# A change to a kernel

A Trainium2 kernel in Tile. Each change is traced through the code before it is run; then its result is given, and at the end why.

## The inputs

From the reference program:

~~~python
D_MODEL = 2048
BATCH = 1
SEQ = 256
DEPTH = 1
DEC_BATCH = 8
DEC_SEQ = 8
PAST_LEN = 2048
PAGE_SIZE = 128
RET_WIDTH = D_MODEL // 2
SGU_WIDTH = D_MODEL - RET_WIDTH
RET_HEADS = 8
RET_DK = RET_WIDTH // RET_HEADS
RET_DV = RET_WIDTH // RET_HEADS
SGU_GROUPS = 8
SGU_CH = SGU_WIDTH // SGU_GROUPS
CHUNK = 128
D_FF = 4 * D_MODEL
IN_WIDTH = 4 * RET_WIDTH + 2 * SGU_WIDTH
ROPE_THETA = 10000.0
EPS = 1e-6
kernel_name = "hybrid_retention_sgu_decoder_step"
_drawn_inputs = setup_inputs
def setup_inputs(seed: int = 0) -> dict:
    key = jax.random.key(seed)
    ks = jax.random.split(key, 24)
    f32 = jnp.float32
    nrm = lambda k, shape, s: jax.random.normal(k, shape, f32) * s
    return {
        "x_prompt": nrm(ks[0], (BATCH, SEQ, D_MODEL), 1.0),
        "x_sample": nrm(ks[1], (DEC_BATCH, DEC_SEQ, D_MODEL), 1.0),
        "state_ret": nrm(ks[2], (DEPTH, DEC_BATCH, RET_HEADS, RET_DK, RET_DV), 0.1),
        "c_prompt": nrm(ks[3], (BATCH, D_MODEL), 1.0),
        "c_sample": nrm(ks[4], (DEC_BATCH, D_MODEL), 1.0),
        "w_ada": nrm(ks[5], (DEPTH, D_MODEL, 6 * D_MODEL), D_MODEL ** -0.5),
        "b_ada": nrm(ks[6], (DEPTH, 6 * D_MODEL), 0.02),
        "g_pre_mix": 1.0 + nrm(ks[7], (DEPTH, D_MODEL), 0.02),
        "g_post_mix": 1.0 + nrm(ks[8], (DEPTH, D_MODEL), 0.02),
        "g_pre_ffn": 1.0 + nrm(ks[9], (DEPTH, D_MODEL), 0.02),
        "g_post_ffn": 1.0 + nrm(ks[10], (DEPTH, D_MODEL), 0.02),
        "w_in": nrm(ks[11], (DEPTH, D_MODEL, IN_WIDTH), D_MODEL ** -0.5),
        "w_s": nrm(ks[12], (DEPTH, SGU_GROUPS, CHUNK, CHUNK), 0.5 * CHUNK ** -0.5),
        "b_s": 1.0 + nrm(ks[13], (DEPTH, SGU_GROUPS, CHUNK), 0.02),
        "ln_g": 1.0 + nrm(ks[14], (DEPTH, SGU_WIDTH), 0.02),
        "ln_b": nrm(ks[15], (DEPTH, SGU_WIDTH), 0.02),
        "w_o": nrm(ks[16], (DEPTH, RET_WIDTH + SGU_WIDTH, D_MODEL), (RET_WIDTH + SGU_WIDTH) ** -0.5),
        "w_ff1": nrm(ks[17], (DEPTH, D_MODEL, D_FF), D_MODEL ** -0.5),
        "w_ff2": nrm(ks[18], (DEPTH, D_FF, D_MODEL), D_FF ** -0.5),
    }
def setup_inputs(seed=0):
    import zlib
    import numpy as np
    out = dict(_drawn_inputs(seed))
    spreads = {}
    factors = {'g_post_mix': 15.0,
     'g_pre_ffn': 54.34,
     'g_post_ffn': 81.103,
     'b_s': 61.833,
     'ln_g': 24.243,
     'ln_b': 23.996}
    for name, (base, spread) in spreads.items():
        noise = np.random.default_rng([zlib.crc32(name.encode()), seed]).standard_normal(out[name].shape)
        drawn = base * np.exp(spread * noise) if base else spread * noise
        out[name] = __import__('jax').numpy.asarray(drawn.astype(out[name].dtype))
    for name, factor in factors.items():
        out[name] = (out[name] * factor).astype(out[name].dtype)
    return out
~~~

## The kernel

This version passes the check below.

~~~python
from contextlib import ExitStack
import numpy as np
import concourse.bass as bass
from concourse import mybir
from concourse._compat import with_exitstack
F32 = mybir.dt.float32
F32R = mybir.dt.float32r
AF = mybir.ActivationFunctionType
ALU = mybir.AluOpType
P = 128
D = 2048
KB = D // P
TP = 256
NB = 8
NS = 8
TS = NB * NS
T = TP + TS
H = 8
DK = 128
PAST = 2048
FF = 4 * D
NC_FF = 4
EPS = 1e-6
NSLOT = 104
NRAW = 4
NHALF = 3
EXTRA_LAST = 16
EXTRA_G = 1
EXTRA_O = 1
GATE_AT = 17
WL_POOL = 3
NPOOL = 4
NY_G = 4
CHUNKS = [1, 1, 2, 4, 8]
N_ORDER = [40 + i for i in range(8)]
for _h in range(8):
    N_ORDER += [_h, 8 + _h, 16 + _h]
U_ORDER = [32 + i for i in range(8)]
U_EARLY = True
if U_EARLY:
    N_ORDER += U_ORDER
    G_ORDER = [24 + i for i in range(8)]
else:
    G_ORDER = U_ORDER + [24 + i for i in range(8)]
ZT = len(N_ORDER)
def _per_piece(ci):
    return 8 if ci == 0 else 16 // CHUNKS[ci]
def _w_in_pieces():
    out, k0 = [], 0
    for ci, kc in enumerate(CHUNKS):
        nt = _per_piece(ci)
        for q in range(0, ZT, nt):
            out.append((list(range(k0, k0 + kc)), N_ORDER[q : q + nt]))
        k0 += kc
    return out + [(list(range(KB)), [t]) for t in G_ORDER]
def _ada_groups():
    pre, k0 = [], 0
    for kc in CHUNKS:
        if kc == 1:
            pre.append([KB + k0, k0])
        else:
            pre += [[KB + k, KB + k + 1, k, k + 1] for k in range(k0, k0 + kc, 2)]
        k0 += kc
    gt1 = [[2 * KB + 4 * q + j for j in range(4)] for q in range(4)]
    ffn = [[4 * KB + k, 4 * KB + k + 1, 3 * KB + k, 3 * KB + k + 1] for k in range(0, KB, 2)]
    gt2 = [[5 * KB + 4 * q + j for j in range(4)] for q in range(4)]
    return pre, gt1, ffn, gt2
@with_exitstack
def hybrid_step(ctx: ExitStack, tc, A, O):
    nc = tc.nc
    slots = ctx.enter_context(tc.tile_pool(name="slots", bufs=NSLOT))
    wp = ctx.enter_context(tc.tile_pool(name="wp", bufs=2))
    cp = ctx.enter_context(tc.tile_pool(name="cp", bufs=1))
    tp = ctx.enter_context(tc.tile_pool(name="tp", bufs=4))
    ps_acc = ctx.enter_context(tc.tile_pool(name="ps_acc", bufs=4, space=bass.MemoryType.PSUM))
    ps_ada = ctx.enter_context(tc.tile_pool(name="ps_ada", bufs=1, space=bass.MemoryType.PSUM))
    ps_sm = ctx.enter_context(tc.tile_pool(name="ps_sm", bufs=3, space=bass.MemoryType.PSUM))
    uid = [0]
    def nm(s):
        uid[0] += 1
        return f"{s}_{uid[0]}"
    def slot(s="z", dt=F32, shape=(P, T)):
        return slots.tile(list(shape), dt, tag="slot", name=nm(s))
    def small(s="sm"):
        return ps_sm.tile([P, 512], F32, tag="sm", name=nm(s))
    V, S, G, PE = nc.vector, nc.scalar, nc.gpsimd, nc.tensor
    def tt(out, a, b, op, eng=None):
        (eng or V).tensor_tensor(out=out, in0=a, in1=b, op=op)
    def sam(t):
        return t[:, TP:T].rearrange("p (b s) -> p b s", b=NB)
    def smod(m, f):
        return m[:, f, 1:9].unsqueeze(2).broadcast_to([P, NB, NS])
    eps = cp.tile([P, 1], F32, name="eps")
    V.memset(eps, EPS)
    cT = cp.tile([P, KB, 9], F32, name="cT")
    S.dma_start(cT, A["c"])
    csil = cp.tile([P, KB, 32], F32, name="csil")
    V.memset(csil, 0.0)
    S.activation(csil[:, :, 0:9], cT, AF.Silu)
    warm = cp.tile([P, 1], F32, name="warm")
    S.activation(warm, csil[:, 0, 0:1], AF.Abs_reciprocal_sqrt, bias=eps)
    vec = cp.tile([P, 160], F32, name="vec")
    S.dma_start(vec, A["vec"])
    cst = cp.tile([P, A["cst"].shape[1]], F32, name="cst")
    S.dma_start(cst, A["cst"])
    ident = cst[:, 0:128]
    ones = cst[:, 128:256]
    sel = cst[:, 384:416]
    sdec = cst[:, 272:288]
    crs = cst[:, 288:352].rearrange("p (h s) -> p h s", h=H)
    bm = cst[:, 352:384].rearrange("p (q b) -> p q b", q=4)
    bada = vec[:, 0:96]
    gvec = [vec[:, 96 + 16 * i : 112 + 16 * i] for i in range(4)]
    b1 = cp.tile([P, 96], F32, name="b1")
    V.tensor_scalar_add(b1, bada, 1.0)
    A1, SH1, G1, A2, SH2, G2 = [
        cp.tile([P, KB, 9], F32, name=n) for n in ("A1", "SH1", "G1", "A2", "SH2", "G2")
    ]
    mods = [SH1, A1, G1, SH2, A2, G2]
    def rsqrt_(out, var, n):
        y, a = [slot("rq") if n == T else tp.tile([P, n], F32, tag=f"rq{n}", name=nm("rq")) for _ in range(2)]
        S.activation(y, var, AF.Abs_reciprocal_sqrt, bias=eps)
        V.scalar_tensor_tensor(out=a, in0=y, scalar=-0.5, in1=y, op0=ALU.mult, op1=ALU.mult)
        V.scalar_tensor_tensor(out=a, in0=var, scalar=EPS, in1=a, op0=ALU.add, op1=ALU.mult)
        V.scalar_tensor_tensor(out=out, in0=a, scalar=1.5, in1=y, op0=ALU.add, op1=ALU.mult)
    def mean_part(pm, q, first, last):
        PE.matmul(pm[:, :T], ones, q, start=first, stop=last)
    def mean_rsqrt(parts, pm=None):
        if pm is None:
            pm = small("pm")
            for i, q in enumerate(parts):
                mean_part(pm, q, i == 0, i == len(parts) - 1)
        r = slot("r")
        rsqrt_(r, pm[:, :T], T)
        return r
    ada_piece = [0]
    def ada_group(feats):
        ncol = P * len(feats)
        nk = 2048 // ncol
        acc = None
        for pc in range(KB // nk):
            w = wp.tile([P, 2048], F32, tag="raw", bufs=NRAW, name=nm("adaw"))
            nc.sync.dma_start(w, A["w_ada"][ada_piece[0]])
            ada_piece[0] += 1
            if acc is None:
                acc = ps_ada.tile([P, 512], F32, tag="ada", name=nm("ada"))
            for k in range(nk):
                kb = pc * nk + k
                j = kb % 4
                PE.matmul(
                    acc[32 * j : 32 * j + 32, :ncol],
                    csil[:, kb, :],
                    w[:, k * ncol : (k + 1) * ncol],
                    start=kb < 4,
                    stop=kb >= KB - 4,
                    tile_position=(0, 32 * j),
                )
            if pc == KB // nk - 1:
                nf = len(feats)
                part = wp.tile([P, 512], F32, tag="part", name=nm("part"))
                V.transpose(part[:, :ncol], acc[:, :ncol])
                pv = part[:, :ncol].rearrange("p (i q r) -> p i q r", i=nf, q=4)
                pt = small("adaT")
                for q in range(4):
                    PE.matmul(pt[32 * q : 32 * q + 32, : 9 * nf], sel, pv[:, :, q, 0:9], start=True, stop=True, tile_position=(0, 32 * q))
                for i, f in enumerate(feats):
                    six, kb = f // KB, f % KB
                    src = pt[:, 9 * i : 9 * i + 9]
                    dst = mods[six][:, kb, :]
                    if six in (0, 3):
                        V.tensor_scalar(dst, src, bada[:, f : f + 1], None, op0=ALU.add)
                    else:
                        sc = (b1 if six in (1, 4) else bada)[:, f : f + 1]
                        gi = {1: 0, 2: 1, 4: 2, 5: 3}[six]
                        V.tensor_scalar(dst, src, sc, gvec[gi][:, kb : kb + 1], op0=ALU.add, op1=ALU.mult)
            yield
    def ada_seq(groups):
        for g in groups:
            yield from ada_group(g)
    def steps(it, n):
        for _ in range(n):
            next(it, None)
    def load_w(src, ncol=KB, eng=None):
        w = wp.tile([P, 2048], F32, tag="raw", bufs=NRAW, name=nm("raw"))
        nc.sync.dma_start(w[:, : P * ncol], src)
        blocks = []
        for c0 in range(0, ncol, 8):
            n = P * min(8, ncol - c0)
            wh = wp.tile([P, 1024], F32R, tag="wh", bufs=NHALF, name=nm("wh"))
            wl = wp.tile([P, 1024], F32R, tag="wl", bufs=NHALF, name=nm("wl"))
            r = w[:, P * c0 : P * c0 + n]
            S.copy(wh[:, :n], r)
            tt(wl[:, :n], r, wh[:, :n].bitcast(F32), ALU.subtract, eng)
            for i in range(0, n, P):
                blocks.append((wh[:, i : i + P], wl[:, i : i + P]))
        return blocks
    def mm3(acc, w, a, start, stop):
        wh, wl = w
        ah, al = a
        PE.matmul(acc[:, :T], wh, ah, start=start, stop=False)
        PE.matmul(acc[:, :T], wh, al, start=False, stop=False)
        PE.matmul(acc[:, :T], wl, ah, start=False, stop=stop)
    def new_acc():
        return ps_acc.tile([P, 512], F32, tag="acc", name=nm("acc"))
    def split(src, eng=None):
        hi, lo = slot("hi", F32R), slot("lo", F32R)
        S.copy(hi, src)
        tt(lo, src, hi.bitcast(F32), ALU.subtract, eng)
        return hi, lo
    def modulate(xt, r, Am, Sm, f, eng=None):
        t = slot("mt")
        V.scalar_tensor_tensor(out=t[:, :TP], in0=xt[:, :TP], scalar=Am[:, f, 0:1], in1=r[:, :TP], op0=ALU.mult, op1=ALU.mult)
        eng = eng or G
        tt(t[:, TP:], xt[:, TP:], r[:, TP:], ALU.mult, eng)
        tt(sam(t), sam(t), smod(Am, f), ALU.mult, eng)
        tt(sam(t), sam(t), smod(Sm, f), ALU.add, eng)
        hi, lo = slot("hi", F32R), slot("lo", F32R)
        S.activation(hi[:, :TP], t[:, :TP], AF.Identity, bias=Sm[:, f, 0:1])
        S.copy(hi[:, TP:], t[:, TP:])
        hb = hi.bitcast(F32)
        V.scalar_tensor_tensor(out=lo[:, :TP], in0=t[:, :TP], scalar=Sm[:, f, 0:1], in1=hb[:, :TP], op0=ALU.add, op1=ALU.subtract)
        tt(lo[:, TP:], t[:, TP:], hb[:, TP:], ALU.subtract)
        return hi, lo
    k0s = [sum(CHUNKS[:i]) for i in range(len(CHUNKS))]
    g_pre, g_gt1, g_ffn, g_gt2 = _ada_groups()
    ada_a, ada_b = ada_seq(g_pre), ada_seq(g_gt1 + g_ffn)
    ada_c = ada_seq(g_gt2)
    x = [slot("x") for _ in range(KB)]
    for i in range(KB):
        (G if i % 3 == 2 else nc.sync).dma_start(x[i], A["x"][i])
    sqx = []
    for i in range(KB):
        sq = slot("sq")
        if i % 2 == 0:
            S.activation(sq, x[i], AF.Square)
            sqx.append(sq)
        else:
            tt(sq, x[i], x[i], ALU.mult)
            tt(sqx[-1], sqx[-1], sq, ALU.add)
            if i % 4 == 3:
                tt(sqx[-2], sqx[-2], sqx[-1], ALU.add)
                sqx.pop()
    r1 = mean_rsqrt(sqx)
    steps(ada_a, 2 * CHUNKS[0])
    gateT = [None] * 8
    rope = {}
    sg = {}
    def sgu_loads():
        def ld(n, cols, src, rows=P):
            t = slot(n)
            nc.sync.dma_start(t[:rows, :cols], src)
            return t
        sg["lng"] = [ld("lng", 256, A["ln_g"][j].partition_broadcast(P)) for j in range(4)]
        sg["lnb"] = [ld("lnb", 256, A["ln_b"][j].partition_broadcast(P)) for j in range(4)]
        sg["tri"] = ld("tri", 192, A["tri"])
        sg["ws"] = [ld("ws", 256, A["w_s"][j]) for j in range(4)]
        sg["wss"] = [ld("wss", 256, A["w_ss"][j], TS) for j in range(2)]
        sg["bs"] = [ld("bs", 256, A["b_s"][j].partition_broadcast(P)) for j in range(4)]
        for n in ("cos", "sin"):
            rope[n] = ld(n, T, A[n])
    def sgu(vs):
        lng, lnb, tri = sg["lng"], sg["lnb"], sg["tri"]
        for j in range(4):
            w = sg["ws"][j][:, :256].rearrange("p (g t) -> p g t", g=2)
            tt(w, w, tri[:, :P].unsqueeze(1).broadcast_to([P, 2, P]), ALU.mult, G)
        for j in range(2):
            w = sg["wss"][j][:TS, :256].rearrange("p (g t) -> p g t", g=4)
            tt(w, w, tri[:TS, P : P + TS].unsqueeze(1).broadcast_to([TS, 4, TS]), ALU.mult, G)
        for j in range(8):
            S.activation(vs[j], vs[j], AF.Gelu_apprx_tanh)
        rows = [P, P, TS]
        gv = [[slot("gv") for _ in range(4)] for _ in range(3)]
        st = [tp.tile([P, 4, 6], F32, tag="st", name=nm("st")) for _ in range(3)]
        mv = cp.tile([P, 3, 2], F32, name="sgu_mv")
        V.memset(mv, 1.0)
        rs = cp.tile([P, 3], F32, name="sgu_rs")
        for t in range(3):
            n = rows[t]
            for j in range(4):
                pt = small("gvT")
                for e in range(2):
                    PE.transpose(pt[:n, P * e : P * (e + 1)], vs[2 * j + e][:, P * t : P * t + n], ident)
                S.copy(gv[t][j][:n, :256], pt[:n, :256])
                V.bn_stats(st[t][:n, j, :], gv[t][j][:n, :256])
            V.bn_aggr(mv[:n, t, :], st[t][:n])
        rsqrt_(rs, mv[:, :, 1], 3)
        for t in (2, 0, 1):
            n = rows[t]
            for j in range(4):
                g = gv[t][j][:n, :256]
                V.tensor_scalar(g, g, mv[:n, t, 0:1], rs[:n, t : t + 1], op0=ALU.subtract, op1=ALU.mult)
                tt(g, g, lng[j][:n, :256], ALU.mult, G)
                tt(g, g, lnb[j][:n, :256], ALU.add, G)
                if t == 2:
                    nc.sync.dma_start(O["v"][j], g)
        sg["gv"] = gv
    def sgu_gate():
        gv = sg.pop("gv")
        for j in range(4):
            ws, wss, bs = sg["ws"][j], sg["wss"][j // 2], sg["bs"][j]
            for e in range(2):
                pg = small("gate")
                cs = slice(P * e, P * (e + 1))
                for t in range(2):
                    PE.matmul(pg[:, P * t : P * (t + 1)], gv[t][j][:, cs], ws[:, cs], start=True, stop=True)
                PE.matmul(pg[:, TP:T], gv[2][j][:TS, cs], wss[:TS, TS * (2 * (j % 2) + e) : TS * (2 * (j % 2) + e + 1)], start=True, stop=True)
                gt = slot("gate")
                tt(gt[:, :TP].rearrange("p (c t) -> p c t", c=2), pg[:, :TP].rearrange("p (c t) -> p c t", c=2),
                   bs[:, cs].unsqueeze(1).broadcast_to([P, 2, P]), ALU.add)
                tt(sam(gt), pg[:, TP:T].rearrange("p (b s) -> p b s", b=NB),
                   bs[:, P * e : P * e + NS].unsqueeze(1).broadcast_to([P, NB, NS]), ALU.add)
                gateT[2 * j + e] = gt
    def rot(q):
        sw = slot("sw")
        S.copy(sw[0:64, :], q[64:128, :])
        S.copy(sw[64:128, :], q[0:64, :])
        tt(q, q, rope["cos"], ALU.mult)
        tt(sw, sw, rope["sin"], ALU.mult)
        tt(q, q, sw, ALU.add)
    oT = [None] * 8
    q_pad = [cp.tile([P, 272], F32, name=f"q_pad{i}") for i in range(2)]
    s_pad = [cp.tile([P, P], F32, name=f"s_pad{i}") for i in range(2)]
    for t in q_pad + s_pad:
        G.memset(t, 0.0)
    def ijs(a):
        return a.rearrange("p (i j s) -> p i j s", i=2, j=4)
    def rows_ijs(a):
        return a.rearrange("p (j c) -> p j c", j=4)[:, :, 0:16].rearrange("p j (i s) -> p i j s", i=2)
    def ret_pair(qkv, pr, o, mv):
        kts, vts = slot("kts"), slot("vts")
        os_ = slot("os")
        s0s, qs = [], []
        for e in range(2):
            h = 2 * pr + e
            q, k, v = qkv[e]
            rot(q)
            rot(k)
            s0 = [slot("s0") for _ in range(4)]
            for i in range(4):
                nc.sync.dma_start(s0[i][:, :256], A["s0"][h, i])
            dm = slot("dm")
            nc.sync.dma_start(dm, A["dmask"][h])
            rw = slice(64 * e, 64 * e + 64)
            c0 = TP if e == 0 else TP - 64
            nr = 64 if e == 0 else 128
            pv = small("pv")
            for t in range(2):
                PE.transpose(pv[:, P * t : P * (t + 1)], v[:, P * t : P * (t + 1)], ident)
            PE.transpose(pv[:nr, 256:384], v[:, c0:T], ident)
            vt = slot("vt")
            V.tensor_copy(vt[:, :256], pv[:, :256])
            V.tensor_copy(vts[rw, :128], pv[rw, 256:384])
            pk = small("pk")
            for t in range(2):
                PE.transpose(pk[:, P * t : P * (t + 1)], k[:, P * t : P * (t + 1)], ident)
            PE.transpose(pk[:nr, 256:384], k[:, c0:T], ident)
            kt = slot("kt")
            for t in range(2):
                S.activation(kt[:, P * t : P * (t + 1)], pk[:, P * t : P * (t + 1)], AF.Copy, scale=sdec[:, 2 * h + t : 2 * h + t + 1])
            S.copy(kts[rw, :128], pk[rw, 256:384])
            sc = small("sc")
            PE.matmul(sc[:, 0:256], k[:, 0:128], q[:, 0:256], start=True, stop=True)
            PE.matmul(sc[:, 256:384], k[:, 128:256], q[:, 128:256], start=True, stop=True)
            PE.matmul(sc[:nr, 384:448], k[:, c0:T], q[:, TP:T], start=True, stop=True)
            sT, sT1, sp = slot("sT"), slot("sT1"), s_pad[pr % 2]
            tt(sT[:, :256], sc[:, :256], dm[:, :256], ALU.mult)
            tt(sT1[:, :128], sc[:, 256:384], dm[:, :128], ALU.mult)
            tt(rows_ijs(sp[rw, :]), ijs(sc[rw, 384:448]), ijs(dm[rw, TP:T]), ALU.mult)
            qp = q_pad[e]
            tt(qp[:].rearrange("p (i r) -> p i r", i=2)[:, :, 0:128].rearrange("p i (j c) -> p i j c", j=4)[:, :, :, 0:8],
               ijs(q[:, TP:T]), crs[:, h, :].unsqueeze(1).unsqueeze(1).broadcast_to([P, 2, 4, NS]), ALU.mult)
            po = small("po")
            PE.matmul(po[:, 0:128], sT[:, 0:128], vt[:, 0:128], start=True, stop=True)
            PE.matmul(po[:, 128:256], sT[:, 128:256], vt[:, 0:128], start=True, stop=False)
            PE.matmul(po[:, 128:256], sT1[:, 0:128], vt[:, 128:256], start=False, stop=True)
            PE.matmul(po[:, 256:384], sp[rw, :], vts[rw, :128], start=True, stop=False)
            for i in range(2):
                for j in range(4):
                    b = 4 * i + j
                    PE.matmul(po[32 * j : 32 * j + 32, 256:384], qp[:, 128 * i + 32 * j : 128 * i + 32 * j + 32],
                              s0[b // 2][:, P * (b % 2) : P * (b % 2) + P], start=False, stop=i == 1, tile_position=(0, 32 * j))
            later.append((h, kt, vt))
            o[h] = slot("o")
            S.copy(o[h][:, :256], po[:, :256])
            S.copy(os_[:, P * e : P * (e + 1)], po[:, 256:384])
            s6 = tp.tile([P, 3, 6], F32, tag="st6", name=nm("st6"))
            m_ = mv[:, h % 4]
            for t in range(2):
                V.bn_stats(s6[:, t, :], o[h][:, P * t : P * (t + 1)])
                V.bn_aggr(m_[:, t, :], s6[:, t, :])
            V.bn_stats(s6[:, 2, :], os_[:, P * e : P * (e + 1)])
            V.bn_aggr(m_[:, 2, :], s6[:, 2, :])
            s0s.append(s0)
        for i in range(4):
            ve = slot("ve")
            tt(ve[:, :256].rearrange("p (b e) -> p b e", b=2), vts[:, :128].unsqueeze(1).broadcast_to([P, 2, P]),
               bm[:, pr, 2 * i : 2 * i + 2].unsqueeze(2).broadcast_to([P, 2, P]), ALU.mult, G)
            pns = [small("pn") for _ in range(2)]
            for e in range(2):
                rw = slice(64 * e, 64 * e + 64)
                PE.matmul(pns[e][:, :256], kts[rw, :128], ve[rw, :256], start=True, stop=True)
            for e in range(2):
                h = 2 * pr + e
                g8 = float((1.0 - 2.0 ** (-5.0 - h)) ** NS)
                sb = s0s[e][i][:, :256]
                V.scalar_tensor_tensor(out=sb, in0=sb, scalar=g8, in1=pns[e][:, :256], op0=ALU.mult, op1=ALU.add)
                nc.sync.dma_start(O["ss"][h, i], sb)
        return os_
    later = []
    def prompt_state():
        h, kt, vt = later.pop(0)
        pp = small("pp")
        for t in range(2):
            PE.matmul(pp[:, :P], kt[:, P * t : P * (t + 1)], vt[:, P * t : P * (t + 1)], start=t == 0, stop=t == 1)
        st = slot("stp")
        S.copy(st[:, :P], pp[:, :P])
        nc.sync.dma_start(O["sp"][h], st[:, :P])
    def ret_norm(hs, o, oss, mv):
        rs = tp.tile([P, 12], F32, tag="rs12", name=nm("rs12"))
        rsqrt_(rs, mv[:].rearrange("p h t c -> p (h t) c")[:, :, 1], 12)
        for h in hs:
            os_ = oss[(h % 4) // 2]
            pt = small("oT")
            for t in range(3):
                src = o[h][:, P * t : P * (t + 1)] if t < 2 else os_[:, P * (h % 2) : P * (h % 2) + P]
                i = 3 * (h % 4) + t
                V.tensor_scalar(src, src, mv[:, h % 4, t, 0:1], rs[:, i : i + 1], op0=ALU.subtract, op1=ALU.mult)
                PE.transpose(pt[:, P * t : P * (t + 1)], src, ident)
            ot = slot("oT")
            S.copy(ot[:, :TP], pt[:, :TP])
            V.tensor_copy(ijs(ot[:, TP:]), rows_ijs(pt[:, 256:384]))
            oT[h] = ot
    z = {}
    hx = []
    pend = {"o": {}, "oss": [], "mv": None}
    mix = [None] * KB
    def mix_u(j, src):
        a = slot("act")
        S.activation(a, src, AF.Gelu_apprx_tanh)
        tt(a, a, gateT[j], ALU.mult)
        mix[8 + j] = split(a)
    def mix_g(j, src):
        a = slot("act")
        S.activation(a, src, AF.Silu)
        tt(a, a, oT[j], ALU.mult)
        mix[j] = split(a)
    def after_tile(ti):
        if ti == 7:
            sgu([z.pop(t) for t in N_ORDER[:8]])
        elif ti == GATE_AT:
            sgu_gate()
        elif ti >= 32:
            mix_u(ti - 32, z.pop(N_ORDER[ti]))
        elif ti > 7 and (ti - 8) % 6 == 5:
            pr = (ti - 8) // 6
            qkv = [[z.pop(c * 8 + 2 * pr + e) for c in range(3)] for e in range(2)]
            if pr % 2 == 0:
                pend["o"], pend["oss"] = {}, []
                pend["mv"] = tp.tile([P, 4, 3, 2], F32, tag="mv", bufs=2, name=nm("mv"))
            pend["oss"].append(ret_pair(qkv, pr, pend["o"], pend["mv"]))
            if pr % 2 == 1:
                ret_norm([2 * pr - 2, 2 * pr - 1, 2 * pr, 2 * pr + 1], pend["o"], pend["oss"], pend["mv"])
    pieces = _w_in_pieces()
    offs = [0]
    for ks, ts_ in pieces:
        offs.append(offs[-1] + P * P * len(ks) * len(ts_))
    def w_in_piece(i):
        ks, ts_ = pieces[i]
        n = len(ks) * len(ts_)
        return load_w(A["w_in"][offs[i] : offs[i + 1]].rearrange("(p c) -> p c", p=P), n, G if i < WL_POOL else V)
    piece = 0
    for ci, kc in enumerate(CHUNKS):
        k0 = k0s[ci]
        last = ci == len(CHUNKS) - 1
        for k in range(k0, k0 + kc):
            hx.append(modulate(x[k], r1, A1, SH1, k, V if ci == 0 else G))
        if last:
            sgu_loads()
        nt = _per_piece(ci)
        npc = -(-ZT // nt)
        extra = 2 * CHUNKS[ci + 1] if not last else EXTRA_LAST
        done = 0
        for g in range(npc):
            w = w_in_piece(piece)
            piece += 1
            want = extra * (g + 1) // npc
            steps(ada_b if last else ada_a, want - done)
            done = want
            for t in range(min(nt, ZT - g * nt)):
                ti = g * nt + t
                f = N_ORDER[ti]
                acc = new_acc()
                for k in range(kc):
                    mm3(acc, w[t * kc + k], hx[k0 + k], k == 0, k == kc - 1)
                if ci == 0:
                    z[f] = slot("z")
                    if ti % 3 == 2:
                        V.tensor_copy(z[f], acc[:, :T])
                    else:
                        S.copy(z[f], acc[:, :T])
                elif kc == 1 and ti % 2 == 0:
                    tmp = slot("zt")
                    S.copy(tmp, acc[:, :T])
                    tt(z[f], z[f], tmp, ALU.add, G)
                else:
                    tt(z[f], z[f], acc[:, :T], ALU.add)
                if last:
                    after_tile(ti)
    for gi, f in enumerate(G_ORDER):
        w = w_in_piece(piece)
        piece += 1
        steps(ada_b, EXTRA_G)
        acc = new_acc()
        for k in range(KB):
            mm3(acc, w[k], hx[k], k == 0, k == KB - 1)
        (mix_u if f >= 32 else mix_g)(f % 8, acc[:, :T])
    def project(name, base, n, act, order, first4, extra, done, w0=None):
        m = 0
        while m < n:
            if m == 0 and first4:
                accs = [new_acc() for _ in range(4)]
                for pc in range(4):
                    w = w0 if w0 and pc == 0 else load_w(A[name][base + pc])
                    extra()
                    for kk in range(4):
                        k = order[4 * pc + kk]
                        for i in range(4):
                            mm3(accs[i], w[4 * kk + i], act[k], pc == 0 and kk == 0, pc == 3 and kk == 3)
                for i in range(4):
                    done(i, accs[i])
                m = 4
                continue
            w = load_w(A[name][base + m])
            extra()
            acc = new_acc()
            for i in range(KB):
                k = order[i]
                mm3(acc, w[k], act[k], i == 0, i == KB - 1)
            done(m, acc)
            m += 1
    xs = [None] * KB
    gm = [None] * KB
    sums = {}
    def add_sq(key, src, final):
        sq = slot("sq")
        S.activation(sq, src, AF.Square)
        if key not in sums:
            sums[key] = [sq]
        elif final:
            sums[key].append(sq)
        else:
            tt(sums[key][0], sums[key][0], sq, ALU.add, G)
    def scale_by(src, Gm, f):
        t = slot("gm")
        V.tensor_scalar(t[:, :TP], src[:, :TP], Gm[:, f, 0:1], None, op0=ALU.mult)
        tt(sam(t), src[:, TP:T].rearrange("p (b s) -> p b s", b=NB), smod(Gm, f), ALU.mult)
        return t
    def done_o(m, acc):
        add_sq("m", acc[:, :T], m == KB - 1)
        gm[m] = scale_by(acc, G1, m)
        xs[m] = slot("x")
        nc.sync.dma_start(xs[m], A["x"][m])
    ks_o = list(range(8, 16)) + list(range(8))
    nat = list(range(KB))
    project("w_o", 0, KB, mix, ks_o, True, lambda: steps(ada_b, EXTRA_O), done_o)
    w0 = load_w(A["w_ff1"][0])
    rm = mean_rsqrt(sums["m"])
    x1 = xs
    pm1 = small("pm")
    for f in list(range(KB - NPOOL, KB)) + list(range(KB - NPOOL)):
        e = V if f < KB - NPOOL else G
        tt(gm[f], gm[f], rm, ALU.mult, e)
        tt(xs[f], xs[f], gm[f], ALU.add, e)
        if e is G:
            tt(gm[f], x1[f], x1[f], ALU.mult, G)
        else:
            S.activation(gm[f], x1[f], AF.Square)
            if f % 4 == 3:
                steps(ada_b, 1)
            if f % 3 == 2:
                for _ in range(2):
                    prompt_state()
    while later:
        prompt_state()
    for f in range(KB):
        mean_part(pm1, gm[f], f == 0, f == KB - 1)
    r2 = mean_rsqrt(None, pm1)
    steps(ada_b, 100)
    h2 = [modulate(x1[f], r2, A2, SH2, f) for f in range(KB)]
    facc = [None] * KB
    for c in range(NC_FF):
        act = [None] * KB
        def done_1(m, acc):
            rl, a = slot("rl"), slot("a")
            S.activation(rl, acc[:, :T], AF.Relu)
            tt(a, rl, rl, ALU.mult, G)
            act[m] = split(a)
        project("w_ff1", 16 * c, KB, h2, nat, c == 0, lambda: steps(ada_c, 1) if c < 2 else None, done_1, w0 if c == 0 else None)
        def done_2(m, acc):
            if c == 0:
                facc[m] = slot("f")
                S.copy(facc[m], acc[:, :T])
                return
            tt(facc[m], facc[m], acc[:, :T], ALU.add)
            if c == NC_FF - 1:
                add_sq("f", facc[m], m == KB - 1)
                facc[m] = scale_by(facc[m], G2, m)
        project("w_ff2", 16 * c, KB, act, nat, False, lambda: None, done_2)
    rf = mean_rsqrt(sums["f"])
    for f in list(range(KB - NY_G, KB)) + list(range(KB - NY_G)):
        e = G if f >= KB - NY_G else V
        tt(facc[f], facc[f], rf, ALU.mult, e)
        tt(facc[f], facc[f], x1[f], ALU.add, e)
        (S if f % 2 else nc.sync).dma_start(O["y"][f], facc[f])
def _consts():
    f4 = np.float32
    inv = f4(1.0) / (10000.0 ** (np.arange(0, DK, 2) / DK)).astype(f4)
    pos = np.concatenate([np.arange(TP), np.tile(PAST + np.arange(NS), NB)]).astype(f4)
    ang = (inv[:, None] * pos[None, :]).astype(f4)
    cos = np.concatenate([np.cos(ang)] * 2, 0).astype(f4)
    sin = np.concatenate([-np.sin(ang), np.sin(ang)], 0).astype(f4)
    gam = 1.0 - 2.0 ** (-5.0 - np.arange(H, dtype=np.float64))
    sc = DK ** -0.5
    dm = np.zeros((H, P, T))
    m, n = np.arange(P)[:, None], np.arange(TP)[None, :]
    sb, ss = np.divmod(np.arange(TS), NS)
    same = (sb[:, None] == sb[None, :]) & (ss[None, :] >= ss[:, None])
    for h in range(H):
        dm[h, :, :TP] = np.where(n >= m, gam[h] ** np.maximum(n - m, 0), 0.0) * sc
        blk = np.where(same, gam[h] ** np.maximum(ss[None, :] - ss[:, None], 0), 0.0) * sc
        dm[h, :TS, TP:] = blk
        dm[h, TS:, TP:] = blk
    cst = np.zeros((P, 416))
    cst[:, 0:128] = np.eye(P)
    cst[:, 128:256] = 1.0 / D
    cst[:, 384:416] = np.tile(np.eye(32), (4, 1))
    for h in range(H):
        for t in range(2):
            cst[:, 272 + 2 * h + t] = gam[h] ** (TP - 1 - (P * t + np.arange(P))) * sc
        cst[:, 288 + 8 * h : 296 + 8 * h] = gam[h] ** (np.arange(NS) + 1.0)
    for pr in range(4):
        for b in range(NB):
            for e in range(2):
                col = np.where(sb == b, gam[2 * pr + e] ** (NS - 1.0 - ss), 0.0) * sc
                cst[64 * e : 64 * e + 64, 352 + 8 * pr + b] = col
    tri = np.zeros((P, 192))
    tri[:, :P] = np.arange(P)[None, :] >= np.arange(P)[:, None]
    tri[:TS, P:] = same
    return {"cos": cos, "sin": sin, "dmask": dm.astype(f4), "cst": cst.astype(f4), "tri": tri.astype(f4)}
def _layout(i):
    g = {k: np.asarray(v) for k, v in i.items()}
    f = np.ascontiguousarray
    r = _consts()
    x = np.concatenate([g["x_prompt"].reshape(TP, D), g["x_sample"].reshape(TS, D)], 0)
    r["x"] = f(x.T).reshape(KB, P, T)
    c = np.concatenate([g["c_prompt"].reshape(1, D), g["c_sample"].reshape(NB, D)], 0)
    r["c"] = f(c.T.reshape(KB, P, 9).transpose(1, 0, 2))
    vecs = [g["b_ada"], g["g_pre_mix"], g["g_post_mix"], g["g_pre_ffn"], g["g_post_ffn"]]
    r["vec"] = f(np.concatenate([v.reshape(-1, P) for v in vecs], 0).T)
    r["ln_g"] = f(g["ln_g"].reshape(4, 256))
    r["ln_b"] = f(g["ln_b"].reshape(4, 256))
    ws = g["w_s"][0]
    r["w_s"] = f(ws.transpose(2, 0, 1).reshape(P, 4, 256).transpose(1, 0, 2))
    wss = np.tile(ws[:, :NS, :NS].transpose(2, 0, 1), (NB, 1, NB))
    r["w_ss"] = f(wss.reshape(TS, 2, 256).transpose(1, 0, 2))
    r["b_s"] = f(g["b_s"].reshape(4, 256))
    s0 = g["state_ret"][0].reshape(4, 2, H, DK, DK)
    r["s0"] = f(s0.transpose(2, 0, 3, 1, 4).reshape(H, 4, P, 256))
    wa = g["w_ada"][0].reshape(KB, P, 96, P)
    out = []
    for gr in sum(_ada_groups(), []):
        nk = 16 // len(gr)
        blk = wa[:, :, gr, :].reshape(KB // nk, nk, P, len(gr) * P)
        out.append(blk.transpose(0, 2, 1, 3).reshape(KB // nk, P, 2048))
    r["w_ada"] = f(np.concatenate(out, 0))
    wi = g["w_in"][0].reshape(KB, P, 48, P)
    out = []
    for ks, ts_ in _w_in_pieces():
        out.append(wi[ks][:, :, ts_, :].transpose(1, 2, 0, 3).reshape(-1))
    r["w_in"] = f(np.concatenate(out, 0))
    def full(w, order, first4):
        k, n = w.shape
        w4 = w.reshape(KB, P, n // P, P)
        out = w4.transpose(2, 1, 0, 3).reshape(n // P, P, 2048).copy()
        if first4:
            for pc in range(4):
                ks = order[4 * pc : 4 * pc + 4]
                out[pc] = w4[ks][:, :, :4, :].transpose(1, 0, 2, 3).reshape(P, 2048)
        return out
    nat = list(range(KB))
    r["w_o"] = f(full(g["w_o"][0], list(range(8, 16)) + list(range(8)), True))
    r["w_ff1"] = f(full(g["w_ff1"][0], nat, True))
    w2 = g["w_ff2"][0]
    r["w_ff2"] = f(np.concatenate([full(w2[D * c : D * (c + 1)], nat, False) for c in range(NC_FF)], 0))
    return r
_OUTS = {
    "y": (KB, P, T),
    "sp": (H, P, P),
    "ss": (H, 4, P, 256),
    "v": (4, TS, 256),
}
def kernel(**inputs):
    import concourse.bacc as _bacc
    import concourse.tile as _tile
    from concourse.bass_utils import run_bass_kernel_spmd as _run
    nc = _bacc.Bacc("TRN2", target_bir_lowering=False, num_devices=1)
    arrays, A, O = {}, {}, {}
    for name, a in _layout(inputs).items():
        arrays[f"in_{name}_dram"] = a
        A[name] = nc.dram_tensor(f"in_{name}_dram", a.shape, mybir.dt.from_np(a.dtype), kind="ExternalInput").ap()
    for name, shape in _OUTS.items():
        O[name] = nc.dram_tensor(f"out_{name}_dram", shape, F32, kind="ExternalOutput").ap()
    with _tile.TileContext(nc) as tc:
        hybrid_step(tc, A, O)
    r = _run(nc, [arrays], core_ids=[0])
    o = {k: np.asarray(r.results[0][f"out_{k}_dram"]) for k in _OUTS}
    y = o["y"].reshape(D, T).T
    yp = np.ascontiguousarray(y[:TP]).reshape(1, TP, D)
    ys = np.ascontiguousarray(y[TP:]).reshape(NB, NS, D)
    sp = o["sp"].reshape(1, 1, H, DK, DK)
    ss = o["ss"].reshape(H, 4, P, 2, P).transpose(1, 3, 0, 2, 4).reshape(1, NB, H, DK, DK)
    v = o["v"].transpose(1, 0, 2).reshape(1, NB, NS, 1024)
    return yp, ys, np.ascontiguousarray(sp), np.ascontiguousarray(ss), np.ascontiguousarray(v)
~~~

## The check

Each version is built for the chip and then run in the instruction-level simulator with its race detector on. The run must end, and the outputs must be finite and agree with the reference within bounds. A version can fail by a data race, a semaphore race, a deadlock, NaN or inf, wrong values, a read of memory that it has not written, or a refusal by the build. The simulator fills memory that was never written with NaN and refuses most reads of bytes that still belong to an earlier tile. Tile gives a tile its slot at its first write; tiles of one tag take their slots in the order in which the code first writes them, while other ready work may be reordered; a deadlock over slots is found when the kernel is built. The race detector takes semaphore waits and drains, with what follows from them, as order. Queue order serves between TensorE's matmuls and transposes, except in the row-tile case below; on another engine it does not order a compute instruction's write after an earlier compute instruction's read, whatever the distance. It also counts as data races, when nothing orders them, two engines on one PSUM bank and 32-partition quadrant, reads included; two matmuls from different row tiles of one tiling mode into one bank and quadrant; and two Pool instructions in which different Q7 cores both read or both write the same 16 partitions, the cores being counted from each operand's start partition. A wait on an engine's compute instruction covers its earlier compute instructions. Most reads of SBUF or PSUM bytes last written under another tensor's name are refused, padding included.

## Change 1, to the kernel above

~~~diff
--- before.py
+++ after.py
@@ -21,16 +21,13 @@
 FF = 4 * D
 NC_FF = 4
 EPS = 1e-6
-NSLOT = 104
+NSLOT = 90
 NRAW = 4
 NHALF = 3
 EXTRA_LAST = 16
 EXTRA_G = 1
 EXTRA_O = 1
 GATE_AT = 17
-WL_POOL = 3
-NPOOL = 4
-NY_G = 4
 CHUNKS = [1, 1, 2, 4, 8]
 N_ORDER = [40 + i for i in range(8)]
 for _h in range(8):
@@ -69,6 +66,7 @@
 def hybrid_step(ctx: ExitStack, tc, A, O):
     nc = tc.nc
     slots = ctx.enter_context(tc.tile_pool(name="slots", bufs=NSLOT))
+    quads = ctx.enter_context(tc.tile_pool(name="quads", bufs=4))
     wp = ctx.enter_context(tc.tile_pool(name="wp", bufs=2))
     cp = ctx.enter_context(tc.tile_pool(name="cp", bufs=1))
     tp = ctx.enter_context(tc.tile_pool(name="tp", bufs=4))
@@ -81,6 +79,8 @@
         return f"{s}_{uid[0]}"
     def slot(s="z", dt=F32, shape=(P, T)):
         return slots.tile(list(shape), dt, tag="slot", name=nm(s))
+    def quad(s):
+        return quads.tile([P, 4, T], F32, tag="quad", name=nm(s))
     def small(s="sm"):
         return ps_sm.tile([P, 512], F32, tag="sm", name=nm(s))
     V, S, G, PE = nc.vector, nc.scalar, nc.gpsimd, nc.tensor
@@ -225,22 +225,20 @@
     g_pre, g_gt1, g_ffn, g_gt2 = _ada_groups()
     ada_a, ada_b = ada_seq(g_pre), ada_seq(g_gt1 + g_ffn)
     ada_c = ada_seq(g_gt2)
-    x = [slot("x") for _ in range(KB)]
-    for i in range(KB):
-        (G if i % 3 == 2 else nc.sync).dma_start(x[i], A["x"][i])
-    sqx = []
-    for i in range(KB):
-        sq = slot("sq")
-        if i % 2 == 0:
-            S.activation(sq, x[i], AF.Square)
-            sqx.append(sq)
-        else:
-            tt(sq, x[i], x[i], ALU.mult)
-            tt(sqx[-1], sqx[-1], sq, ALU.add)
-            if i % 4 == 3:
-                tt(sqx[-2], sqx[-2], sqx[-1], ALU.add)
-                sqx.pop()
-    r1 = mean_rsqrt(sqx)
+    xq = [quad("x") for _ in range(4)]
+    x = [xq[i // 4][:, i % 4, :] for i in range(KB)]
+    for i in range(4):
+        nc.sync.dma_start(xq[i], A["x"][i])
+    pm0 = small("pm")
+    for i in range(4):
+        sa = wp.tile([P, 2, T], F32, tag="wh", bufs=NHALF, name=nm("sqa"))
+        sb = wp.tile([P, 2, T], F32, tag="wl", bufs=NHALF, name=nm("sqb"))
+        S.activation(sa, xq[i][:, 0:2, :], AF.Square)
+        tt(sb, xq[i][:, 2:4, :], xq[i][:, 2:4, :], ALU.mult)
+        tt(sa, sa, sb, ALU.add)
+        for j in range(2):
+            mean_part(pm0, sa[:, j, :], i + j == 0, i == 3 and j == 1)
+    r1 = mean_rsqrt(None, pm0)
     steps(ada_a, 2 * CHUNKS[0])
     gateT = [None] * 8
     rope = {}
@@ -250,18 +248,20 @@
             t = slot(n)
             nc.sync.dma_start(t[:rows, :cols], src)
             return t
-        sg["lng"] = [ld("lng", 256, A["ln_g"][j].partition_broadcast(P)) for j in range(4)]
-        sg["lnb"] = [ld("lnb", 256, A["ln_b"][j].partition_broadcast(P)) for j in range(4)]
+        def row4(n, src):
+            t = quad(n)
+            nc.sync.dma_start(t[:, :, :256], src)
+            return t
+        sg["lng"] = row4("lng", A["ln_g"].partition_broadcast(P))
+        sg["lnb"] = row4("lnb", A["ln_b"].partition_broadcast(P))
         sg["tri"] = ld("tri", 192, A["tri"])
-        sg["ws"] = [ld("ws", 256, A["w_s"][j]) for j in range(4)]
+        sg["ws"] = row4("ws", A["w_s"])
         sg["wss"] = [ld("wss", 256, A["w_ss"][j], TS) for j in range(2)]
-        sg["bs"] = [ld("bs", 256, A["b_s"][j].partition_broadcast(P)) for j in range(4)]
-        for n in ("cos", "sin"):
-            rope[n] = ld(n, T, A[n])
+        sg["bs"] = row4("bs", A["b_s"].partition_broadcast(P))
     def sgu(vs):
         lng, lnb, tri = sg["lng"], sg["lnb"], sg["tri"]
         for j in range(4):
-            w = sg["ws"][j][:, :256].rearrange("p (g t) -> p g t", g=2)
+            w = sg["ws"][:, j, :256].rearrange("p (g t) -> p g t", g=2)
             tt(w, w, tri[:, :P].unsqueeze(1).broadcast_to([P, 2, P]), ALU.mult, G)
         for j in range(2):
             w = sg["wss"][j][:TS, :256].rearrange("p (g t) -> p g t", g=4)
@@ -289,15 +289,15 @@
             for j in range(4):
                 g = gv[t][j][:n, :256]
                 V.tensor_scalar(g, g, mv[:n, t, 0:1], rs[:n, t : t + 1], op0=ALU.subtract, op1=ALU.mult)
-                tt(g, g, lng[j][:n, :256], ALU.mult, G)
-                tt(g, g, lnb[j][:n, :256], ALU.add, G)
+                tt(g, g, lng[:n, j, :256], ALU.mult, G)
+                tt(g, g, lnb[:n, j, :256], ALU.add, G)
                 if t == 2:
                     nc.sync.dma_start(O["v"][j], g)
         sg["gv"] = gv
     def sgu_gate():
         gv = sg.pop("gv")
         for j in range(4):
-            ws, wss, bs = sg["ws"][j], sg["wss"][j // 2], sg["bs"][j]
+            ws, wss, bs = sg["ws"][:, j, :], sg["wss"][j // 2], sg["bs"][:, j, :]
             for e in range(2):
                 pg = small("gate")
                 cs = slice(P * e, P * (e + 1))
@@ -447,6 +447,9 @@
     def after_tile(ti):
         if ti == 7:
             sgu([z.pop(t) for t in N_ORDER[:8]])
+            for n in ("cos", "sin"):
+                rope[n] = slot(n)
+                nc.sync.dma_start(rope[n], A[n])
         elif ti == GATE_AT:
             sgu_gate()
         elif ti >= 32:
@@ -467,7 +470,7 @@
     def w_in_piece(i):
         ks, ts_ = pieces[i]
         n = len(ks) * len(ts_)
-        return load_w(A["w_in"][offs[i] : offs[i + 1]].rearrange("(p c) -> p c", p=P), n, G if i < WL_POOL else V)
+        return load_w(A["w_in"][offs[i] : offs[i + 1]].rearrange("(p c) -> p c", p=P), n)
     piece = 0
     for ci, kc in enumerate(CHUNKS):
         k0 = k0s[ci]
@@ -538,7 +541,7 @@
                 mm3(acc, w[k], act[k], i == 0, i == KB - 1)
             done(m, acc)
             m += 1
-    xs = [None] * KB
+    xs = [None] * 4
     gm = [None] * KB
     sums = {}
     def add_sq(key, src, final):
@@ -558,32 +561,29 @@
     def done_o(m, acc):
         add_sq("m", acc[:, :T], m == KB - 1)
         gm[m] = scale_by(acc, G1, m)
-        xs[m] = slot("x")
-        nc.sync.dma_start(xs[m], A["x"][m])
+        if m % 4 == 0:
+            xs[m // 4] = quad("xs")
+            nc.sync.dma_start(xs[m // 4], A["x"][m // 4])
     ks_o = list(range(8, 16)) + list(range(8))
     nat = list(range(KB))
+    S.activation(warm, csil[:, 0, 0:1], AF.Abs_reciprocal_sqrt, bias=eps)
     project("w_o", 0, KB, mix, ks_o, True, lambda: steps(ada_b, EXTRA_O), done_o)
     w0 = load_w(A["w_ff1"][0])
     rm = mean_rsqrt(sums["m"])
-    x1 = xs
+    x1 = [xs[f // 4][:, f % 4, :] for f in range(KB)]
     pm1 = small("pm")
-    for f in list(range(KB - NPOOL, KB)) + list(range(KB - NPOOL)):
-        e = V if f < KB - NPOOL else G
-        tt(gm[f], gm[f], rm, ALU.mult, e)
-        tt(xs[f], xs[f], gm[f], ALU.add, e)
-        if e is G:
-            tt(gm[f], x1[f], x1[f], ALU.mult, G)
-        else:
-            S.activation(gm[f], x1[f], AF.Square)
-            if f % 4 == 3:
-                steps(ada_b, 1)
-            if f % 3 == 2:
-                for _ in range(2):
-                    prompt_state()
+    for f in range(KB):
+        tt(gm[f], gm[f], rm, ALU.mult)
+        tt(x1[f], x1[f], gm[f], ALU.add)
+        S.activation(gm[f], x1[f], AF.Square)
+        mean_part(pm1, gm[f], f == 0, f == KB - 1)
+        if f % 4 == 3:
+            steps(ada_b, 1)
+        if f % 4 == 1:
+            for _ in range(2):
+                prompt_state()
     while later:
         prompt_state()
-    for f in range(KB):
-        mean_part(pm1, gm[f], f == 0, f == KB - 1)
     r2 = mean_rsqrt(None, pm1)
     steps(ada_b, 100)
     h2 = [modulate(x1[f], r2, A2, SH2, f) for f in range(KB)]
@@ -607,10 +607,9 @@
                 facc[m] = scale_by(facc[m], G2, m)
         project("w_ff2", 16 * c, KB, act, nat, False, lambda: None, done_2)
     rf = mean_rsqrt(sums["f"])
-    for f in list(range(KB - NY_G, KB)) + list(range(KB - NY_G)):
-        e = G if f >= KB - NY_G else V
-        tt(facc[f], facc[f], rf, ALU.mult, e)
-        tt(facc[f], facc[f], x1[f], ALU.add, e)
+    for f in range(KB):
+        tt(facc[f], facc[f], rf, ALU.mult)
+        tt(facc[f], facc[f], x1[f], ALU.add)
         (S if f % 2 else nc.sync).dma_start(O["y"][f], facc[f])
 def _consts():
     f4 = np.float32
@@ -652,7 +651,7 @@
     f = np.ascontiguousarray
     r = _consts()
     x = np.concatenate([g["x_prompt"].reshape(TP, D), g["x_sample"].reshape(TS, D)], 0)
-    r["x"] = f(x.T).reshape(KB, P, T)
+    r["x"] = f(x.T.reshape(4, 4, P, T).transpose(0, 2, 1, 3))
     c = np.concatenate([g["c_prompt"].reshape(1, D), g["c_sample"].reshape(NB, D)], 0)
     r["c"] = f(c.T.reshape(KB, P, 9).transpose(1, 0, 2))
     vecs = [g["b_ada"], g["g_pre_mix"], g["g_post_mix"], g["g_pre_ffn"], g["g_post_ffn"]]
@@ -660,7 +659,7 @@
     r["ln_g"] = f(g["ln_g"].reshape(4, 256))
     r["ln_b"] = f(g["ln_b"].reshape(4, 256))
     ws = g["w_s"][0]
-    r["w_s"] = f(ws.transpose(2, 0, 1).reshape(P, 4, 256).transpose(1, 0, 2))
+    r["w_s"] = f(ws.transpose(2, 0, 1).reshape(P, 4, 256))
     wss = np.tile(ws[:, :NS, :NS].transpose(2, 0, 1), (NB, 1, NB))
     r["w_ss"] = f(wss.reshape(TS, 2, 256).transpose(1, 0, 2))
     r["b_s"] = f(g["b_s"].reshape(4, 256))
~~~

### Trace

1. Hunks in order.
 - `NSLOT` 104 to 90. `WL_POOL`, `NPOOL` and `NY_G` are removed.
 - A new pool `quads` has 4 buffers of `[P, 4, T]` F32.
 - The x load goes to four quads. Squares go into tags `wh`/`wl`, and the sum runs through PSUM tile `pm0` in tag `sm`.
 - `lng`, `lnb`, `ws`, `bs` become quads. `tri` and `wss` stay slots. `cos`/`sin` leave `sgu_loads`.
 - `sgu` and `sgu_gate` index the quads by `j`.
 - `after_tile(7)` now loads `cos`/`sin` into slots after `sgu`.
 - `w_in_piece` computes `wl` on Vector only.
 - `xs` becomes four quads, filled in `done_o` when `m % 4 == 0`. A `warm` activation is added.
 - The x1 loop and the y loop run on Vector, with `mean_part` inline.
 - Host layouts of `x` and `w_s` change.

2. Space. A slot is 320*4 = 1280 B, so 90 take 115200. Quads take 4*5120 = 20480, together 135680 against 133120 before. `wp`: raw 4*8192 = 32768, wh and wl 12288 each, part 4096, making 61440. `cp`: 32+576+2048+32+640+1664+384+3456+32+32+2176+1024 = 12096. `tp`: rq3 128, rq12 256, st 384, st6 384, rs12 256, mv 192, making 1600. The total is 210816 B. The Trainium skill's SBUF page leaves 224 - 16 = 208 KiB, or 212992 B. It fits by about 2,000 B.

3. Layout of x. `x.T.reshape(4, 4, P, T).transpose(0, 2, 1, 3)` gives [quad, partition, j, t], and `x[i] = xq[i // 4][:, i % 4, :]` reads feature block 4*(i//4)+i%4. Correct. In `w_s`, `(P, 4, 256)` puts pair j at `[:, j, :256]`, as read. `A["ln_g"].partition_broadcast(P)` is [P, 4, 256], matching `t[:, :, :256]`.

4. Mean. For i = 0, `sa` holds the squares of blocks 0 and 1, plus those of 2 and 3. Start is `i + j == 0`, only the first matmul; stop is i = 3, j = 1. Eight matmuls cover 16 blocks. `sa` is 2560 B inside a 4096 B buffer. Three `wh` buffers recycle once the matmuls have read them, so no cycle arises.

5. Quad rotation. `lng` takes the fifth quad and needs `xq[0]` released. All `modulate` calls, k = 15 included, are issued before `sgu_loads()`. `xs[0]` to `xs[3]` reuse `lng`, `lnb`, `ws`, `bs`, all last read in `sgu` or `sgu_gate`, long before `done_o`. Unwritten columns 256:320 of a quad are not read, as `cs` ends at 256. Closed.

6. Do 90 slots suffice at `sgu`? After the last `modulate`: z holds 40 (8+24+8, all made at ci = 0), hx holds 16*2 = 32, tri 1, wss 2: total 75. `gv` for t = 0 and 1 adds 8, making 83. The t = 2 copies add 4 while `vs` tiles fall away after their last transposes. That stays at or below 87. This place closes.

7. After `sgu`: z 32, hx 32, gv 12, wss 2, cos and sin 2, which is 80. `tri` is gone, and so is r1. `gv` and `wss` stay until `GATE_AT = 17`; hx is read by `for k in range(KB): mm3(acc, w[k], hx[k], ...)` in the G loop.

8. First pair: `(ti - 8) % 6 == 5` gives ti = 13, before 17. For e = 0, first writes in order are sw (freed), s0 x4 making 84, dm 85, vt 86, vts 87. v is free after its transposes: 86. kt 87, kts 88. k is free after `sc`: 87. sT 88, sT1 89. It just fits. Then q, dm, sT and sT1 go: 85. o 86, os_ 87.

9. Cross-check of the 87. z 29, hx 32, gv 12, wss 2, rope 2 make 77. Retained from e = 0 are s0 4 (updated only in the `for i in range(4)` loop after both heads), vt and kt (in `later` until `prompt_state`), kts, vts, o, os_, which are 10.

10. For e = 1: `sw` takes 88 and is freed twice. Then `s0 = [slot("s0") for _ in range(4)]` is filled by four DMAs: 88, 89, 90, and the fourth would be the 91st. dm, vt, kt, sT and sT1 would follow, reaching a peak of 94.

11. Can anything release a slot meanwhile? The e = 0 s0 tiles need `ve` and the `pns` matmuls, which read `kts`/`vts` rows written by e = 1. Those come after `vt`, whose first write follows s0 in the one tag's order. Can the gate matmuls run ahead and free `gv`? Their `small("gate")` tiles follow e = 1's `pv`, `pk`, `sc`, `po` in tag `sm` with 3 buffers. `pv` is released only after the copies into `vt` and `vts`, and that into `vt` needs a slot. `gt` is also a later slot. The z tiles 14 to 39 are consumed later still. `later` is drained after `w_o`. No release is reachable.

12. Does the same count fit the passing constant? There `ws` and `bs` add 8 slots at this place: 94+8 = 102, under 104. So the count agrees with 104. The change takes away 14 slots while only 8 users leave here. At pair 1, after the gate, the peak is about 89, which would fit 90; only the first pair overruns.

13. Remaining places, briefly. The x1 loop writes `gm[f]` by activation after Vector has read it, with Tile's waits. `pm1` stays open beside `prompt_state` and `adaT` smalls, leaving two of three buffers for them. The `warm` rewrite is ordered by Tile. The PSUM accumulation in `pm1` has its own bank. No fault here.

14. Weighing: layouts, quads and space close. The slot demand of the first `ret_pair` exceeds 90 on any schedule, because every holder waits on work behind the blocked s0 write. The forecast is a slot deadlock found when the kernel is built.

Verdict before the run: it deadlocks (chance of passing: 8 in 100).

### Result

The version deadlocked.

~~~text
DeadlockException: Deadlock detected!
Tile kt_574_2949 (needed by I-2950, InstActivation from kernel.py::359) is waiting for a slot of tag 'slot' of pool 'slots' (bufs=90); all of that tag's slots are held by cos_515_2628, dm_570_2936, gv_486_2501, gv_487_2502, gv_488_2503, gv_489_2504, gv_490_2505, gv_491_2506, gv_492_2507, gv_493_2508, gv_494_2509, gv_495_2510, gv_496_2511, gv_497_2512, hi_126_498, hi_209_811, hi_212_822, hi_23_187, hi_294_1275, hi_297_1286, hi_300_1297, hi_303_1308, hi_424_2123, hi_427_2134, hi_430_2145, hi_433_2156, hi_436_2167, hi_439_2178, hi_442_2189, hi_445_2200, kt_557_2879, kts_544_2843, lo_127_499, lo_2 [cut]
Tile xs_1089_5957 (needed by I-5958, InstDMACopy from kernel.py::566) is waiting for a slot of tag 'quad' of pool 'quads' (bufs=4); all of that tag's slots are held by bs_453_2218, ws_450_2212, xs_1032_5567, xs_1049_5659.
Tile part_903_4612 (needed by I-4613, InstStreamTranspose from kernel.py::161) is waiting for a slot of tag 'part' of pool 'wp' (bufs=2); all of that tag's slots are held by part_631_3234, part_783_3994.
Tile ada_919_4701 (needed by I-4702, InstMatmult from kernel.py::150) is waiting for a slot of tag 'ada' of pool 'ps_ada' (bufs=1); all of that tag's slots are held by ada_860_4361.
Tile raw_956_4989 (needed by I-4990, InstDMACopy from kernel.py::185) is waiting for a slot of tag 'raw' of pool 'wp' (bufs=4); all of that tag's slots are held by adaw_918_4699, adaw_929_4772, adaw_939_4844, adaw_949_4916.
If the tiles on a line above must be live at the same time, raise bufs= for their tag or give some of them another tag.
  line 712, in kernel: with _tile.TileContext(nc) as tc:
~~~

## Trying a fix

Steps 7 to 11 found this: `kt_574` is the second head's `kt` of the first `ret_pair`, while `gv_486` to `gv_497` stay held until `GATE_AT = 17`, after that pair at 13. The list is cut, and the wait stands later than step 10's fourth `s0`. Running the gate before 13 supplies the slots.

~~~diff
--- before.py
+++ after.py
@@ -28,5 +28,5 @@
 EXTRA_G = 1
 EXTRA_O = 1
-GATE_AT = 17
+GATE_AT = 12
 CHUNKS = [1, 1, 2, 4, 8]
 N_ORDER = [40 + i for i in range(8)]
~~~

At 12 the gate starts from at most 80 slots and peaks near 82; twelve `gv` and two `wss` go, eight gates stay, leaving 74. The first pair's rise of 14 then peaks at 88. The later pairs reach about 89, as before, so the margin is one slot. Space is unchanged, and 12 does not displace the pair's branch at 13. A miscount in a later phase, or a race that the deadlock hid in the quads or the `pm1` loop, remains possible. Chance of passing: 87 in 100.

The patched version passed the check.

The pass confirms that running `sgu_gate` before the first `ret_pair` frees enough slots; the patched version was not run on a chip. It cures the fault and gives up only the later place of the gate, after that pair. "peaks at 88" and "the margin is one slot" count code order: with q, k and v of the second head released early, the pairs need 87 and 88, leaving two slots. Any `GATE_AT` from 8 to 12 would serve by the same count.

## Why change 1 failed

The rule is the stated one: within a tag, first writes keep code order, so a slot held for work that depends on a first write of that tag at or behind the blocked one cannot come free. From 87 held, the two `sw` tiles of the second head come and go, and its q, k and v can then go without a further slot, which leaves 84. Four `s0`, `dm` and `vt` fill 90, and `kt` would be the 91st. Before the change 104 covered this: 93 at the peak plus eight `ws` and `bs` tiles, 101.

On a chip. The build stops while the instructions are being ordered, so no program exists and nothing reaches a chip.

The trace in hindsight. The forecast of the trace and its cause were right; steps 7 to 9 decided it with the 87 held tiles. Step 10 is false in "the fourth would be the 91st": q, k and v of e = 1 can be released first, so the fourth `s0` is the 88th. Its "peak of 94" is 93 on that schedule (`sT` 92, `sT1` 93).

Step 11 is false in "No release is reachable": those three are reachable; the `s0`, `gv` and later z tiles are not. Step 12 carries the 94 on into "102", which is 101 on that schedule; it still fits 104. Step 14 is false in "every holder waits on work behind the blocked s0 write": no `s0` write of this pair is blocked, and q, k and v of e = 1 do not wait on the write that is.

The first result settles the slot question. The fit of step 2 and step 5's reuse of quads, by `lng`, `lnb`, `ws` and `bs` and then directly by `xs`, are borne out by the patched version, which keeps both and ran to the end.

To carry over. When `bufs` of a shared tag is cut, count the tiles live at the densest point in order of first write, here the second head of the first `ret_pair`. Before naming the tile that blocks, release each tile whose remaining readers depend on no first write of that tag at or behind the one being tested.
